# Transformer stack with pooling, differential and sparse attention, and product-key experts

A Trainium2 kernel in Tile, and a series of changes to it. Each change is traced through the code, then its result is given.

The kernel runs 256 tokens as two tiles of 128 rows through several mixing layers, feed-forward blocks and a product-key expert layer, keeping the residual in `xt`. Weights stream in by DMA, and `split_one` divides those without a `call` into a float32r high and low part, so that `mm3` forms their products with three matmuls. Python generators such as `proj_cols`, `select` and `out_proj_k` are stepped in turn, and `pipeline` staggers the stages of the attention units, so that projections fill the gaps between scores, softmax, transposes and value products. PSUM tiles come from the rings `mm`, `tr` and `sm`, while SBUF pools are opened and closed layer by layer. Tile tracks which instructions touch each tile and places the waits between engines and on slot reuse.

## The inputs

The reference program's inputs, by name, type and shape:

~~~text
x: float32 [1, 256, 1024]
mem: float32 [1, 256, 1024]
norm_g: float32 [2, 3, 1024]
ffn_w_up: float32 [2, 2, 1024, 5632]
ffn_w_down: float32 [2, 2, 2816, 1024]
mem_norm_g: float32 [1024]
mem_w_kv: float32 [2, 1024, 1024]
pool_w_in: float32 [1, 1024, 1536]
pool_w_group: float32 [1, 4, 256, 256]
pool_scale: float32 [1, 1024]
pool_w_out: float32 [1, 1536, 1024]
diff_w_in: float32 [1, 1024, 3584]
diff_lambda: float32 [1, 4, 64]
diff_norm_g: float32 [1, 128]
diff_w_out: float32 [1, 1536, 1024]
mlstm_w_in: float32 [0, 1024, 4616]
mlstm_conv_w: float32 [0, 4, 2048]
mlstm_gate_b: float32 [0, 2, 4]
mlstm_norm_g: float32 [0, 1024]
mlstm_w_out: float32 [0, 1536, 1024]
gla_w_in: float32 [0, 1024, 3600]
gla_gate_w2: float32 [0, 16, 512]
gla_gate_b: float32 [0, 512]
gla_norm_g: float32 [0, 1024]
gla_w_out: float32 [0, 1536, 1024]
final_norm_g: float32 [1024]
c_2: float32 [1, 1024]
w_ada_2: float32 [1, 1024, 6144]
b_ada_2: float32 [1, 6144]
norm_attn_2: float32 [1, 1024]
norm_ffn_2: float32 [1, 1024]
w_in_2: float32 [1, 1024, 3396]
w_out_2: float32 [1, 1024, 1024]
rel_bias_2: float32 [16, 32]
peer_wq_2: float32 [1, 1024, 2048]
peer_subkeys_2: float32 [1, 8, 2, 128, 128]
peer_u_2: float32 [1, 16384, 1024]
peer_v_2: float32 [1, 16384, 1024]
norm_final_2: float32 [1024]
~~~

## The kernel

This version passes the check below. Parts that the changes do not touch are left out, as marked.

~~~python
import itertools
import math
from contextlib import ExitStack
import concourse.bass as bass
import concourse.tile as tile
from concourse import mybir
from concourse._compat import with_exitstack
F32 = mybir.dt.float32
F32R = mybir.dt.float32r
BF16 = mybir.dt.bfloat16
I32 = mybir.dt.int32
U32 = mybir.dt.uint32
AF = mybir.ActivationFunctionType
OP = mybir.AluOpType
AX = mybir.AxisListType
PSUM = bass.MemoryType.PSUM
P = 128
D = 1024
S = 256
NT = S // P
NEG = -1e30
USED = -3e38
EPS = 1e-6
SUBLN_EPS = 1e-5
LAM_INIT = 0.8 - 0.6 * math.exp(-0.3 * 1)
BUCKET_STARTS = list(range(17)) + [23, 32, 46, 64, 91, 128, 182]
NE = 128
AHEAD = 78
FIRST = 52
GT = 16
GI = 8
class Split:
    def __init__(self, hi, lo):
        self.hi, self.lo = hi, lo
    def __getitem__(self, i):
        return self.hi[i], self.lo[i]
def pipeline(units, order):
    for tick in range(len(units) + max(d for _, d in order)):
        for s, d in order:
            if s is None:
                yield
                continue
            n = tick - d
            if 0 <= n < len(units) and s < len(units[n]):
                units[n][s]()
        yield
@with_exitstack
def kernel_body(ctx: ExitStack, tc: tile.TileContext, A, LAY, stop=None):
    nc = tc.nc
    ctx.enter_context(tc.manual_schedule())
    V, ACT, G, PE = nc.vector, nc.scalar, nc.gpsimd, nc.tensor
    def pool(name, bufs=1, **kw):
        return tc.tile_pool(name=name, bufs=bufs, reuse_waits="tile", **kw)
# ... lines 54 to 56 left out
    def pmm():
        return ps.tile([P, 512], F32, name="mm", tag="mm", bufs=4)
    def ptr():
        return ps.tile([P, 512], F32, name="tr", tag="tr", bufs=2)
    def psm():
        return ps.tile([P, 512], F32, name="sm", tag="sm", bufs=2)
    def small(shape, name, dt=F32, bufs=4):
        return cst.tile(shape, dt, name=name, tag=name, bufs=bufs)
    def row(ap, n=D, eng=None):
        r = cst.tile([P, n], F32, name="grow", tag="grow", bufs=2)
        (eng or G).dma_start(r, bass.AP(tensor=ap.tensor, offset=ap.offset, ap=[[0, P], [1, n]]))
        return r
    def dump(tiles):
        for t in range(NT):
            nc.sync.dma_start(A["out"][0, t * P:(t + 1) * P, :], tiles[t])
    xt = [cst.tile([P, D], F32, name=f"x{t}") for t in range(NT)]
    hT = Split(cst.tile([P, 8, S], F32R, name="hT_hi"), cst.tile([P, 8, S], F32R, name="hT_lo"))
    ident = cst.tile([P, P], F32, name="ident")
    mhalf = cst.tile([P, 16], F32, name="mhalf")
    ones = cst.tile([P, 1], F32, name="ones")
    junk = cst.tile([P, 512], BF16, name="junk")
    items = []
    st = {"load": 0, "split": 0, "use": 0, "nsplit": 0, "raw": {}, "s": {}}
    deferred = []
    cfg = {"raw": 5, "ahead": 4}
    CH = 1024
    wpool = ctx.enter_context(pool("wp", side="right"))
    wstack = ctx.enter_context(ExitStack())
    wpool2 = wstack.enter_context(pool("wp2", side="right"))
    def chunks(name):
        ap = A[name]
        for off, nk, w in LAY[name]:
            yield bass.AP(tensor=ap.tensor, offset=ap.offset + off, ap=[[nk * w, P], [1, nk * w]]), nk, w
    def add_weight(name, lo=0, hi=None):
        for ap, nk, w in list(chunks(name))[lo:hi]:
            items.append((ap, nk, w, None))
    def load_to(n):
        while st["load"] < min(n, len(items)):
            ap, nk, w = items[st["load"]][:3]
            if st["load"] < dense and st["load"] % 5 == 4:
                r = wpool2.tile([P, CH], F32, name="raw", tag="raw", bufs=1)
            else:
                r = wpool.tile([P, CH], F32, name="raw", tag="raw", bufs=4)
            nc.sync.dma_start(r[:, :nk * w], ap)
            st["raw"][st["load"]] = r
            st["load"] += 1
    def split_one():
        j = st["split"]
        load_to(j + cfg["raw"])
        _, nk, w, call = items[j][:4]
        n = nk * w
        r = st["raw"].pop(j)
        if call is not None:
            call(r[:, :n].rearrange("p (k w) -> p k w", w=w))
        else:
            p_ = wpool2 if j < dense and st["nsplit"] % 2 else wpool
            st["nsplit"] += 1
            hi = p_.tile([P, CH], F32R, name="whi", tag="whi", bufs=4)
            lo = p_.tile([P, CH], F32R, name="wlo", tag="wlo", bufs=4)
            ACT.activation(hi[:, :n], r[:, :n], AF.Copy)
            V.tensor_tensor(lo[:, :n], r[:, :n], hi[:, :n].bitcast(F32), op=OP.subtract)
            st["s"][j] = Split(hi[:, :n].rearrange("p (k w) -> p k w", w=w), lo[:, :n].rearrange("p (k w) -> p k w", w=w))
        st["split"] += 1
        load_to(j + 1 + cfg["raw"])
    def nextw():
        while items[st["use"]][3] is not None:
            st["use"] += 1
        j = st["use"]
        ahead, k = 0, j + 1
        while k < len(items) and ahead < cfg["ahead"]:
            ahead += items[k][3] is None
            k += 1
        while st["split"] < k:
            split_one()
        st["use"] += 1
        return st["s"].pop(j), items[j][1], items[j][2]
    def split_more(n):
        for _ in range(n):
            split_one()
    def fetch(n):
        got, k = [], 0
        for _ in range(n):
            c, nk, w = nextw()
            got += [(c, kk, k + kk) for kk in range(nk)]
            k += nk
        return got
    strip_hook = []
    def run_deferred():
        while deferred:
            deferred.pop(0)()
        for f in strip_hook:
            f()
    def mm3(out, a, b, start, stop):
        PE.matmul(out, a[0], b[0], start=start, stop=False)
        PE.matmul(out, a[0], b[1], start=False, stop=False)
        PE.matmul(out, a[1], b[0], start=False, stop=stop)
    def split_evac(dst, src, scale=None, dve=False):
        hi, lo = dst
        if scale is None:
            if dve:
                V.tensor_copy(hi, src)
            else:
                ACT.activation(hi, src, AF.Copy)
            V.tensor_tensor(lo, src, hi.bitcast(F32), op=OP.subtract)
        else:
            if dve:
                V.tensor_scalar(hi, src, scale, None, op0=OP.mult)
            else:
                ACT.activation(hi, src, AF.Copy, scale=scale)
            V.scalar_tensor_tensor(lo, src, scale, hi.bitcast(F32), op0=OP.mult, op1=OP.subtract)
    def rows_mm(p, act, got, t, c0, w, K):
        for c, k, kt in got:
            mm3(p, act[:, kt, t * P:(t + 1) * P], c[:, k, c0:c0 + w], kt == 0, kt == K - 1)
    def proj_row(act, n, before, w=512):
# ... lines 171 to 178 left out
        return out
    def proj_col(act, got, ct, out):
        for c, k, kt in got:
            mm3(out, c[:, k, ct * P:(ct + 1) * P], act[:, kt, :], kt == 0, kt == 7)
    def proj_cols(act, n, n_ct, evac):
        got = fetch(n)
        for c0 in range(0, n_ct, 2):
            p = pmm()
            m = min(2, n_ct - c0)
            for j in range(m):
                if j:
                    yield
                proj_col(act, got, c0 + j, p[:, j * S:(j + 1) * S])
            evac(c0, m, p[:, :m * S].rearrange("p (j t) -> p j t", t=S))
            yield
        run_deferred()
    def drain(*gens):
        for g in gens:
            for _ in g:
                pass
    def tr(out, in_):
        PE.transpose(out, in_, ident)
    def rsq(out, ss, n, eps):
        m = small([P, 16], "ms")
        w = ss.shape[1]
        V.tensor_scalar(m[:, :w], ss, 1.0 / n, eps, op0=OP.mult, op1=OP.add)
        G.tensor_tensor(out, m[:, :w], mhalf[:, :w], op=OP.pow)
    def sumsq(src, out, scale=1.0):
        ACT.activation(junk[:, :src.shape[1]], src, AF.Square, scale=scale, accum_out=out)
    class Norm:
        deep = False
        def __init__(self, g, eng=None):
            self.g = row(g, eng=eng)
            self.rstd = small([P, NT], "rstd", bufs=3)
            self.ss = small([P, NT, 2], "ssn", bufs=2)
            self.xg = {}
            self.late = []
        def pre(self, t, h, src=None, p=None):
            src = xt[t] if src is None else src
            xg = (p or cst).tile([P, 512], F32, name="xg", tag="xg", bufs=4 if p else 2)
# ... lines 219 to 222 left out
        def T(self, t, h, dst=None):
            xg = self.xg.pop((t, h))
            p = ptr()
            for k in range(4):
                tr(p[:, k * P:(k + 1) * P], xg[:, k * P:(k + 1) * P])
            split_evac((dst or hT)[:, h * 4:h * 4 + 4, t * P:(t + 1) * P], p.rearrange("p (k t) -> p k t", k=4))
        def stats(self, t):
            s1 = small([P, 1], "ss")
            V.tensor_tensor(s1, self.ss[:, t, 0:1], self.ss[:, t, 1:2], op=OP.add)
            rsq(self.rstd[:, t:t + 1], s1, D, EPS)
        def before(self, t):
# ... lines 234 to 237 left out
    class ModNorm:
        deep = True
        def __init__(self, i, g, hh):
            self.i = i
            self.g = row(g) if g is not None else None
            self.hh = hh
            self.ss = small([P, NT, 4], "ssm", bufs=2)
            self.t = {}
            self.keep, self.got = [], []
            j = 24 * i
            self.sh, self.sc = mod[:, j:j + 8], mod[:, j + 8:j + 16]
            self.a = None
# ... lines 250 to 269 left out
            def keep():
                V.scalar_tensor_tensor(xt[t], xt[t], r, self.g, op0=OP.mult, op1=OP.mult)
# ... lines 272 to 277 left out
        def realT(self, t):
# ... lines 279 to 282 left out
            for h in range(2):
# ... lines 284 to 286 left out
                f = cst.tile([P, 512], F32, name="xg", tag="xg", bufs=2)
# ... lines 288 to 300 left out
    def out_proj(act, K, groups, update, nxt, first=None):
# ... lines 302 to 326 left out
        nxt.late = [lambda: nxt.T(1, 1)]
    def out_proj_k(segs, update, nxt, tail=2, ahead=None):
        p = [[pmm() for _ in range(2)] for _ in range(NT)]
        n = len(segs)
        def mm(t, h, gis, gots):
            for gi in gis:
                act, k0 = segs[gi]
                for c, k, _ in gots[gi][h]:
                    mm3(p[t][h], act[:, k0 + k, t * P:(t + 1) * P], c[:, k, :], gi == 0 and k == 0, gi == n - 1 and k == 1)
        gots = {}
        for gi in range(n - tail):
            gots[gi] = [fetch(1), fetch(1)]
            for t in range(NT):
                for h in range(2):
                    mm(t, h, [gi], gots)
                if t:
                    run_deferred()
                yield
        was = dict(cfg)
        cfg.update(ahead=8 - 2 * tail)
        for gi in range(n - tail, n):
            gots[gi] = [fetch(1), fetch(1)]
        cfg.update(was)
        for t in range(NT):
            for h in range(2):
                cut = n - 1 if nxt.deep and t and h else n
                mm(t, h, range(n - tail, cut), gots)
                if cut < n:
                    was = dict(cfg)
                    cfg.update(ahead=0)
                    ahead.append(fetch(4))
                    nxt.realT(0)
                    mm(t, h, range(cut, n), gots)
                    if tail > 2:
                        split_more(1)
                update(t, h, p[t][h])
                nxt.pre(t, h)
                if not nxt.deep and (t or h):
                    nxt.T(*((0, 0), (0, 1), (1, 0))[2 * t + h - 1])
                if h:
                    nxt.stats(t)
                if cut < n:
                    ahead.append(fetch(4))
                    cfg.update(was)
                yield
        if not nxt.deep:
            nxt.late = [lambda: nxt.T(1, 1)]
    def half_add(t, h, p):
        s = xt[t][:, h * 512:(h + 1) * 512]
        V.scalar_tensor_tensor(s, p, 0.5, s, op0=OP.mult, op1=OP.add)
    def plain_add(t, h, p):
        s = xt[t][:, h * 512:(h + 1) * 512]
        V.tensor_tensor(s, p, s, op=OP.add)
    def ada_piece(b, r):
        blk, k0 = b // 4, 2 * (b % 4)
        if k0 == 0:
            st["acc"] = st["fp"].tile([P, 512], F32, name="acc", tag="acc", bufs=2)
# ... lines 384 to 392 left out
    def ada_sum(blk, acc):
        kind, h = blk // 2, blk % 2
        p = psm()
        if kind in (2, 5):
            PE.matmul(p[0:1, :], ones[:, 0:1], acc, start=True, stop=True)
            gr = st["fp"].tile([1, 512], F32, name="gr", tag="gr", bufs=1)
# ... lines 399 to 411 left out
    def ffn(n, nxt, stk):
        fp = stk.enter_context(pool("ffn"))
        st["fp"] = fp
        gT = Split(fp.tile([P, 22, S], F32R, name="gT_hi"), fp.tile([P, 22, S], F32R, name="gT_lo"))
        rb = fp.tile([P, S], F32, name="frb")
# ... lines 417 to 424 left out
        s0, g0 = (fp.tile([P, 2, S], F32, name=x, tag=x, bufs=2) for x in ("silu", "gate"))
# ... lines 426 to 430 left out
        for b in range(1, 11):
            s = fp.tile([P, 2, S], F32, name="silu", tag="silu", bufs=2)
            def evac(c0, m, p):
# ... lines 434 to 444 left out
                else:
                    g = fp.tile([P, 2, S], F32, name="gate", tag="gate", bufs=2)
# ... lines 447 to 457 left out
    XS = 128 ** -0.5
    def mem_units(sp, qT, rstd, kT, v, dst, tags):
        turn = itertools.cycle(tags)
        def make(hp, t):
            e = {}
            def s0():
                p = psm()
                pv = p.rearrange("p (j m) -> p j m", j=2)
                for j in range(2):
                    PE.matmul(pv[:, j], qT[:, 2 * hp + j, t * P:(t + 1) * P], kT[:, 2 * hp + j, :], start=True, stop=True)
                rs = small([P, 1], "xscale", bufs=4)
                V.tensor_scalar(rs, rstd[:, t:t + 1], XS, None, op0=OP.mult)
                mx, nb, sm, rc = (small([P, 2], x, bufs=6) for x in ("mx", "nb", "sum", "rc"))
                V.tensor_reduce(mx, pv, axis=AX.X, op=OP.max)
                V.tensor_scalar(nb, mx, rs, -1.0, op0=OP.mult, op1=OP.mult)
                ee = sp.tile([P, 2, S], F32, name="e", tag=next(turn), bufs=1)
                for j in range(2):
                    ACT.activation(ee[:, j], pv[:, j], AF.Exp, bias=nb[:, j:j + 1], scale=rs, accum_out=sm[:, j:j + 1])
                e["e"], e["s"], e["r"] = ee, sm, rc
            def s1():
                V.reciprocal(e["r"], e["s"])
                for j in range(2):
                    V.tensor_scalar(e["e"][:, j], e["e"][:, j], e["r"][:, j:j + 1], None, op0=OP.mult)
            def s2():
                p = ptr()
                for j in range(2):
                    for m in range(2):
                        i = 2 * j + m
                        tr(p[:, i * P:(i + 1) * P], e["e"][:, j, m * P:(m + 1) * P])
                e["p"] = sp.tile([P, 4, P], F32, name="pt", tag="pt", bufs=2)
                V.tensor_copy(e["p"], p.rearrange("p (i t) -> p i t", i=4))
            def s3():
                p = ptr()
                for j in range(2):
                    for m in range(2):
                        PE.matmul(p[:, j * P:(j + 1) * P], v[:, m, (2 * hp + j) * P:(2 * hp + j + 1) * P], e["p"][:, 2 * j + m, :],
                                  start=m == 0, stop=m == 1)
                split_evac(dst[:, 2 * hp:2 * hp + 2, t * P:(t + 1) * P], p[:, :2 * P].rearrange("p (j t) -> p j t", j=2), dve=True)
            return [s0, s1, s2, s3]
        return [make(hp, t) for hp in range(2) for t in range(NT)]
    def step(*gens):
        for g in gens:
            next(g, None)
    cols = cst.tile([P, 89], F32, name="cols")
    silc, bada, gains = cols[:, :8], cols[:, 8:56], [cols[:, 56:64], cols[:, 64:72]]
    mod = cst.tile([P, 48], F32, name="mod")
    gdram = dr.tile([2, D], F32, name="gdram")
# ... lines 505 to 508 left out
    KT, VV = {}, {}
    for l, p_ in ((1, kv1p), (0, kv0p)):
        KT[l] = p_.tile([P, 4, S], F32, name=f"kT{l}")
        VV[l] = p_.tile([P, 2, 512], F32, name=f"v{l}")
    memst = ExitStack()
    mp = memst.enter_context(pool("mem"))
    mt = [mp.tile([P, D], F32, name=f"mem{t}") for t in range(NT)]
# ... lines 516 to 560 left out
    tab = mp.tile([16, 32], F32, name="tab")
    G.dma_start(tab, A["rel_bias_2"])
    lp = mp.tile([P, 4, 64], F32, name="lp")
    G.dma_start(lp, bass.AP(tensor=A["diff_lambda"].tensor, offset=A["diff_lambda"].offset, ap=[[0, P], [64, 4], [1, 64]]))
    mT = Split(mp.tile([P, 8, S], F32R, name="mT_hi"), mp.tile([P, 8, S], F32R, name="mT_lo"))
# ... lines 566 to 568 left out
    def mem_T(t, h):
# ... lines 570 to 572 left out
        fs[t, h] = mp.tile([P, 4, P], F32, name="xg", tag="xg", bufs=4)
# ... lines 574 to 600 left out
    rb = mp.tile([P, S], F32, name="mrb")
# ... lines 602 to 624 left out
    rdram = dr.tile([16, 384], F32, name="rdram")
    rr = mp.tile([16, 384], F32, name="rr")
# ... lines 627 to 640 left out
    with pool("pl") as sp:
        cat = Split(sp.tile([P, 12, S], F32R, name="cat_hi"), sp.tile([P, 12, S], F32R, name="cat_lo"))
        pb = sp.tile([P, 4, 384], F32, name="poolB")
        G.dma_start(pb, A["pool_band"])
        psc = cols[:, 72:80]
        u = [sp.tile([P, D], F32, name=f"u{t}") for t in range(NT)]
        qT = sp.tile([P, 4, S], F32, name="xq")
# ... lines 648 to 702 left out
    with pool("df") as sp:
        cat = Split(sp.tile([P, 12, S], F32R, name="cat_hi"), sp.tile([P, 12, S], F32R, name="cat_lo"))
        nd = sp.tile([P, S], F32, name="nd")
        G.dma_start(nd, A["neg_dist"])
        v = sp.tile([P, NT, D], F32, name="v")
        qx = sp.tile([P, 4, S], F32, name="xq")
        q = [sp.tile([P, 4, S], F32, name="q", tag=f"q{b}", bufs=1) for b in range(2)]
        k = [sp.tile([P, 4, S], F32, name="k", tag=f"k{b}", bufs=1) for b in range(2)]
        rb = sp.tile([P, S], F32, name="rb")
        oh = {}
        def make(t, h):
            w = (t + 1) * P
            b = {}
            def s0():
                pc = []
                for c in range(2):
                    p = psm().rearrange("p (j s) -> p j s", j=2)
                    r = slice(c * 64, (c + 1) * 64)
                    for j in range(2):
                        PE.matmul(p[:, j, :w], q[h // 4][r, h % 4 + j, t * P:(t + 1) * P], k[h // 4][r, h % 4 + j, :w], start=True, stop=True)
                    pc.append(p)
                es, rcs, mxs, nbs, sms = [], [], [], [], []
                for c in range(2):
                    e = sp.tile([P, 2, S], F32, name="e", tag="e", bufs=6)
                    for j in range(2):
                        V.scalar_tensor_tensor(e[:, j, :w], nd[:, S - w:], 8.0 * 2.0 ** -(h + j + 1), pc[c][:, j, :w],
                                               op0=OP.mult, op1=OP.add)
                    es.append(e)
                for c in range(2):
                    e = es[c]
                    mx, nb, sm, rc = (small([P, 2], x, bufs=6) for x in ("mx", "nb", "sum", "rc"))
                    V.tensor_reduce(mx, e[:, :, :w], axis=AX.X, op=OP.max)
                    V.tensor_scalar(nb, mx, -0.125, None, op0=OP.mult)
                    for j in range(2):
                        ACT.activation(e[:, j, :w], e[:, j, :w], AF.Exp, bias=nb[:, j:j + 1], scale=0.125, accum_out=sm[:, j:j + 1])
                    sms.append(sm)
                    rcs.append(rc)
                b["e"], b["sm"], b["rc"] = es, sms, rcs
            def s1():
                es, rcs = b["e"], b["rc"]
                V.reciprocal(rcs[0], b["sm"][0])
                V.reciprocal(rcs[1], b["sm"][1])
                V.tensor_scalar(rcs[1], rcs[1], nlam, None, op0=OP.mult)
                for j in range(2):
                    V.tensor_scalar(es[1][:, j, :w], es[1][:, j, :w], rcs[1][:, j:j + 1], None, op0=OP.mult)
                for j in range(2):
                    V.scalar_tensor_tensor(es[0][:, j, :w], es[0][:, j, :w], rcs[0][:, j:j + 1], es[1][:, j, :w],
                                           op0=OP.mult, op1=OP.add)
            def s2():
                es = b["e"]
                p = ptr()
                n = 2 * (t + 1)
                for j in range(2):
                    for m in range(t + 1):
                        i = j * (t + 1) + m
                        tr(p[:, i * P:(i + 1) * P], es[0][:, j, m * P:(m + 1) * P])
                pt = sp.tile([P, 4, P], F32, name="pt", tag="pt", bufs=2)
                V.tensor_copy(pt[:, :n, :], p[:, :n * P].rearrange("p (m t) -> p m t", t=P))
                b["p"] = pt
            def s3():
                if h % 4 == 0:
                    oh[t, h // 4] = sp.tile([P, 4, P], F32, name="ov", tag="ov", bufs=2)
                ov = oh[t, h // 4]
                o = ptr()
                for j in range(2):
                    hh = h + j
                    for m in range(t + 1):
                        PE.matmul(o[:, j * P:(j + 1) * P], b["p"][:, j * (t + 1) + m, :], v[:, m, hh * P:(hh + 1) * P],
                                  start=m == 0, stop=m == t)
                ACT.activation(ov[:, h % 4:h % 4 + 2, :], o[:, :2 * P].rearrange("p (h d) -> p h d", h=2), AF.Copy)
                if h % 4 == 2:
                    b["ss"] = small([P, 4], "oss")
                    for j in range(4):
                        sumsq(ov[:, j], b["ss"][:, j:j + 1])
# ... lines 777 to 791 left out
        def v_part(h):
            got = fetch(4)
            for t in range(NT):
                n4.before(t)
                p = pmm()
                rows_mm(p, hT, got[:4], t, 0, 512, 8)
                yield
                rows_mm(p, hT, got[4:], t, 0, 512, 8)
                ACT.activation(v[:, t, h * 512:(h + 1) * 512], p, AF.Copy, scale=n4.rstd[:, t:t + 1])
                if t:
                    run_deferred()
                yield
        drain(v_part(0))
        rbb = bcast_rows(rb, n4.rstd)
        def qk(dst):
            return proj_cols(hT, 4, 4, lambda c0, m, p: V.tensor_tensor(dst[:, c0:c0 + m, :], p, rbb, op=OP.mult))
# ... lines 808 to 814 left out
        for i, _ in enumerate(pipeline(units, [(5, 6), (1, 2), (4, 4), (None, 0), (6, 6), (0, 0), (3, 3), (2, 2)])):
            for _ in range(counts[i] if i < len(counts) else 1):
                step(fill)
        drain(o)
    kv1.close()
    if stop == "diff":
        return dump(xt)
    s2st = ctx.enter_context(ExitStack())
    stp = s2st.enter_context(pool("strip", side="right"))
    strip = stp.tile([P, 16, S], F32, name="strip")
    tmst = ctx.enter_context(ExitStack())
    tmp_ = tmst.enter_context(pool("flip", side="right"))
    def strips():
        flip = tmp_.tile([P, P], F32, name="flip")
        G.iota(flip, pattern=[[1, P]], base=0, channel_multiplier=1, allow_small_or_imprecise_dtypes=True)
        V.tensor_scalar(flip, flip, float(P - 1), None, op0=OP.is_equal)
        rs = {}
        for b in range(9):
            if b < 8:
                rs[b] = tmp_.tile([P, 2, S], F32, name="rs", tag="rs", bufs=2)
                nc.scalar.dma_start(rs[b], bass.AP(tensor=rdram.tensor, offset=rdram.offset + b * 2 * 384,
                                                   ap=[[1, P], [384, 2], [1, S]]))
            def turn(b=b - 1):
                p = psm()
                PE.matmul(p, flip, rs.pop(b).rearrange("p h j -> p (h j)"), start=True, stop=True)
                ACT.activation(strip[:, 2 * b:2 * b + 2, :], p.rearrange("p (h j) -> p h j", h=2), AF.Copy)
            yield turn if b else lambda: None
    todo_strips = strips()
# ... lines 843 to 847 left out
    def m1_make(fp):
        return ModNorm(0, A["final_norm_g"], lambda t: fp.tile([P, D], F32, name="hh", tag="hh", bufs=2))
# ... lines 850 to 858 left out
    mvp = [pmm() for _ in range(NT)]
    iqp, ixp = pmm(), psm()
    rows_mm(mvp[0], hT, gotv[:6], 0, 0, 512, 8)
    m1.finish()
# ... lines 863 to 865 left out
    ixs = cst.tile([P, 512], F32, name="xg", tag="xg", bufs=2)
    ACT.activation(ixs[:68, :S], ixp[:68, :S], AF.Copy)
    proj_col(hT, got, 0, iqp[:, :S])
    idx = []
    for t in range(NT):
        idx.append(psm())
        PE.transpose(idx[t][:, :68], ixs[:68, t * P:(t + 1) * P], ident[:68, :68])
    proj_col(hT, got, 1, iqp[:, S:])
    rows_mm(mvp[1], hT, gotv, 1, 0, 512, 8)
    fst.close()
    class Gated:
        def __init__(self, g):
            self.g = g
        def __call__(self, t, h, p):
            s = slice(h * 512, (h + 1) * 512)
            tmp = cst.tile([P, 512], F32, name="xg", tag="xg", bufs=2)
            V.tensor_tensor(tmp, p, self.g[:, s], op=OP.mult)
            V.tensor_tensor(xt[t][:, s], xt[t][:, s], tmp, op=OP.add)
    atst = ctx.enter_context(ExitStack())
    sp = atst.enter_context(pool("at"))
    fut = sp.tile([P, S], F32, name="fut")
    nc.scalar.dma_start(fut, A["neg_dist"])
    iqT = sp.tile([P, 2, S], F32, name="iqT")
    ikT = sp.tile([P, S], F32, name="ikT")
    iw = sp.tile([P, NT, 4], F32, name="iw")
    M = sp.tile([P, NT, S], F32, name="M")
    yA = Split(sp.tile([P, 4, S], F32R, name="yA_hi"), sp.tile([P, 4, S], F32R, name="yA_lo"))
    yB = Split(hT.hi[:, 4:8, :], hT.lo[:, 4:8, :])
    aq = sp.tile([P, 8, S], F32, name="aq", tag="aq", bufs=1)
    ak = sp.tile([P, 8, S], F32, name="ak", tag="ak", bufs=1)
    av = sp.tile([P, NT, D], F32, name="av")
    iks = []
    for t in range(NT):
        p = idx[t]
        if t == 0:
            ACT.activation(av[:, t, :512], mvp[t], AF.Copy)
        V.tensor_scalar(iw[:, t], p[:, 64:68], 0.5, None, op0=OP.mult)
        ss, ri = small([P, 1], "ss"), small([P, 1], "r2")
        sumsq(p[:, :64], ss)
        rsq(ri, ss, 64, EPS)
        iks.append(sp.tile([P, 2, 64], F32, name="ik", tag="ik", bufs=2))
        for j in range(2):
            V.tensor_scalar(iks[t][:, j], p[:, :64], ri, None, op0=OP.mult)
    ACT.activation(iqT, iqp.rearrange("p (j t) -> p j t", j=2), AF.Copy)
    split_more(4)
    ACT.activation(av[:, 1, :512], mvp[1], AF.Copy)
    V.tensor_scalar(fut, fut, NEG / 2, NEG, op0=OP.is_lt, op1=OP.mult)
    g1 = row(gdram[0])
    gb = row(A["b_ada_2"][0, 2048:3072])
    G.tensor_tensor(g1, g1, gb, op=OP.add)
    run_deferred()
    def select(t):
        w = (t + 1) * P
        sc = sp.tile([P, S], F32, name="score", tag="score", bufs=2)
        rel = {}
        for j in range(2):
            p = psm().rearrange("p (i s) -> p i s", i=2)
            r = slice(j * 64, (j + 1) * 64)
            for i in range(2):
                PE.matmul(p[:, i, :w], iqT[r, i, t * P:(t + 1) * P], ikT[r, :w], start=True, stop=True)
            rel[j] = sp.tile([P, 2, S], F32, name="rel", tag="rel", bufs=2)
            ACT.activation(rel[j][:, :, :w], p[:, :, :w], AF.Relu)
        for h in range(4):
# ... lines 929 to 932 left out
            else:
                V.scalar_tensor_tensor(sc[:, :w], x_, c, sc[:, :w], op0=OP.mult, op1=OP.add)
        V.tensor_tensor(sc[:, :w], sc[:, :w], fut[:, S - w:], op=OP.add)
        yield
        for i in range(8):
            m8 = small([P, 8], "m8")
            V.max(m8, sc[:, :w])
            V.match_replace(sc[:, :w], m8, sc[:, :w], USED)
            if i % 2:
# ... lines 942 to 944 left out
    def col_evac(dst, b):
        return lambda c0, m, p: ACT.activation(dst[:, 4 * b + c0:4 * b + c0 + m, :], p, AF.Copy)
    def v_part():
        got = fetch(4)
        for t in range(NT):
            p = pmm()
            rows_mm(p, hT, got[:4], t, 0, 512, 8)
            yield
            rows_mm(p, hT, got[4:], t, 0, 512, 8)
            ACT.activation(av[:, t, 512:], p, AF.Copy)
            if t:
                run_deferred()
            yield
    def make(t, g):
        w = (t + 1) * P
        b = {}
        def s0():
            pj = []
            for j in range(2):
                p = psm().rearrange("p (i s) -> p i s", i=2)
                r = slice(j * 64, (j + 1) * 64)
                for i in range(2):
                    ct = 2 * g + i
                    PE.matmul(p[:, i, :w], aq[r, ct, t * P:(t + 1) * P], ak[r, ct, :w], start=True, stop=True)
                pj.append(p)
            b["e"], b["s"] = [], []
            for j in range(2):
                bias = strip[:, 4 * g + j:4 * g + j + 3:2, S - w:]
                e = sp.tile([P, 2, S], F32, name="e", tag="e", bufs=6)
                V.scalar_tensor_tensor(e[:, :, :w], pj[j][:, :, :w], 0.125, bias, op0=OP.mult, op1=OP.add)
                b["e"].append(e)
            if g >= 2:
                for j in range(2):
                    e = b["e"][j][:, :, :w]
                    V.tensor_tensor(e, e, M[:, t, None, :w].to_broadcast([P, 2, w]), op=OP.add)
            for j in range(2):
                e = b["e"][j]
                mx, nb, sm = (small([P, 2], x, bufs=6) for x in ("mx", "nb", "sum"))
                V.tensor_reduce(mx, e[:, :, :w], axis=AX.X, op=OP.max)
                V.tensor_scalar(nb, mx, -1.0, None, op0=OP.mult)
                for i in range(2):
                    ACT.activation(e[:, i, :w], e[:, i, :w], AF.Exp, bias=nb[:, i:i + 1], accum_out=sm[:, i:i + 1])
                b["s"].append(sm)
        def s1():
            rcs = [small([P, 2], "rc", bufs=6) for _ in range(2)]
            for j in range(2):
                V.reciprocal(rcs[j], b["s"][j])
            for j in range(2):
                for i in range(2):
                    e = b["e"][j][:, i, :w]
                    V.tensor_scalar(e, e, rcs[j][:, i:i + 1], None, op0=OP.mult)
        def s2():
            n = 2 * (t + 1)
            b["p"] = []
            for j in range(2):
                p = ptr()
                for i in range(2):
                    for m in range(t + 1):
                        c = i * (t + 1) + m
                        tr(p[:, c * P:(c + 1) * P], b["e"][j][:, i, m * P:(m + 1) * P])
                pt = sp.tile([P, 4, P], F32, name="pt", tag="pt", bufs=4)
                V.tensor_copy(pt[:, :n, :], p[:, :n * P].rearrange("p (m t) -> p m t", t=P))
                b["p"].append(pt)
        def s3():
            p = psm()
            for i in range(2):
                for j in range(2):
                    h = 4 * g + 2 * i + j
                    for m in range(t + 1):
                        PE.matmul(p[j * 64:(j + 1) * 64, i * P:(i + 1) * P], av[:, m, h * 64:(h + 1) * 64],
                                  b["p"][j][:, i * (t + 1) + m, :], start=m == 0, stop=m == t)
            y, c = (yA, 2 * g) if g < 2 else (yB, 2 * g - 4)
            split_evac(y[:, c:c + 2, t * P:(t + 1) * P], p[:, :2 * P].rearrange("p (i t) -> p i t", i=2), dve=True)
        return [s0, s1, s2, s3]
    se = [select(0), select(1)]
    for i, _ in enumerate(itertools.chain(proj_cols(hT, 4, 4, col_evac(aq, 0)), proj_cols(hT, 4, 4, col_evac(ak, 0)))):
        if i == 0:
            for t in range(NT):
                q_ = ptr()
                tr(q_[:, :P], iks[t].rearrange("p a b -> p (a b)"))
                ACT.activation(ikT[:, t * P:(t + 1) * P], q_[:, :P], AF.Copy)
        else:
            step(*se)
    drain(*se)
    nhh = iter(("aq", "ak"))
    m2 = ModNorm(1, None, lambda t: sp.tile([P, D], F32, name="hh2", tag=next(nhh), bufs=1))
    o = out_proj_k([(yA, 0), (yA, 2), (yB, 0), (yB, 2)], Gated(g1), m2, 2, m2.got)
    fill = itertools.chain(proj_cols(hT, 4, 4, col_evac(aq, 1)), proj_cols(hT, 4, 4, col_evac(ak, 1)), v_part(), o)
    units = [make(t, g) for h in range(2) for t in range(NT) for g in (2 * h, 2 * h + 1)]
    counts = [1, 0] + [1] * 7 + [0, 2, 0, 1, 0, 2, 0, 1, 0, 2, 1, 0, 0]
    for n, _ in zip(counts, pipeline(units, [(1, 2), (None, 0), (3, 3), (2, 2), (0, 0)])):
        for _ in range(n):
            step(fill)
    drain(fill)
    if stop == "attn":
        return dump(xt)
    got = m2.got
    def q_rows(b, t):
        p = pmm()
        rows_mm(p, hT, got[b], t, 0, 512, 8)
        return p
# ... lines 1046 to 1051 left out
    v16 = [pq.tile([P, 16, 16], F32, name=f"v16{t}") for t in range(NT)]
    i16 = [pq.tile([P, 16, 16], U32, name=f"i16{t}") for t in range(NT)]
    q1st = ctx.enter_context(ExitStack())
    pq1 = q1st.enter_context(pool("pq1"))
    subk = pq1.tile([P, 16, P], F32, name="subk")
    nc.scalar.dma_start(subk, A["subk"])
    def top16(jobs):
        for r in range(2):
            a, b = 8 * r, 8 * r + 8
            for v_, i_, src in jobs:
                V.max(v_[:, a:b], src)
            for v_, i_, src in jobs:
                V.max_index(i_[:, a:b], v_[:, a:b], src)
# ... lines 1065 to 1067 left out
    jobs = []
    def pop():
        if jobs:
            top16(jobs.pop(0))
    def score(b, qT, t):
        p = ptr()
        for j in range(4):
            PE.matmul(p[:, j * P:(j + 1) * P], qT[:, j, t * P:(t + 1) * P], subk[:, 4 * b + j, :], start=True, stop=True)
        sc = pq.tile([P, 4, P], F32, name="sc", tag="sc", bufs=4)
        ACT.activation(sc, p.rearrange("p (j n) -> p j n", j=4), AF.Copy)
        jobs.append([(v16[t][:, 4 * b + j], i16[t][:, 4 * b + j], sc[:, j]) for j in range(4)])
    qr = {}
    def keep_rows(b, t, p):
        qr[b, t] = pq1.tile([P, 512], F32, name="qr", tag="qr", bufs=4)
        if t:
            ACT.activation(qr[b, t], p, AF.Copy)
        else:
            V.tensor_copy(qr[b, t], p)
    def turned():
        for b in range(2):
            qT = pq1.tile([P, 4, S], F32, name="pqT", tag="pqT", bufs=2)
            for t in range(NT):
                p = ptr()
                for j in range(4):
                    tr(p[:, j * P:(j + 1) * P], qr[b, t][:, j * P:(j + 1) * P])
                ACT.activation(qT[:, :, t * P:(t + 1) * P], p.rearrange("p (j t) -> p j t", j=4), AF.Copy)
                yield
                score(b, qT, t)
# ... lines 1096 to 1098 left out
    keep_rows(1, 0, q_rows(1, 0))
    step(tq)
    keep_rows(0, 1, q_rows(0, 1))
    split_more(4)
    step(tq)
    keep_rows(1, 1, q_rows(1, 1))
    step(tq)
    pop()
    late_scores = []
    for b in range(2, 4):
        if b == 3:
            cfg["ahead"] = 2
        qT = pq1.tile([P, 4, S], F32, name="pqU", tag="pqU", bufs=2)
        for i, _ in enumerate(proj_cols(hT, 4, 4, lambda c0, m, p: ACT.activation(qT[:, c0:c0 + m, :], p, AF.Copy))):
            step(tq)
            if b == 2:
                step(tq)
            if late_scores:
                late_scores.pop(0)()
            pop()
        late_scores = [lambda b=b, qT=qT, t=t: score(b, qT, t) for t in range(NT)]
    for f in late_scores:
# ... lines 1121 to 1124 left out
    dp = ctx.enter_context(pool("dq", side="right"))
    cfg.update(raw=4, ahead=2)
    act = {}
    apool = None
    def s_step():
        n = len(act)
        u, _, _ = nextw()
        p = psm()[:, :S]
        early = n % (AHEAD + 2) < FIRST
        act[n] = (dp if early else apool).tile([P, S], F32, name="act", tag="act", bufs=FIRST if early else AHEAD + 2 - FIRST)
        for k in range(8):
# ... lines 1136 to 1140 left out
    i1T = dp.tile([P, S], BF16, name="i1T")
    i2T = dp.tile([P, S], BF16, name="i2T")
    gp = dp.tile([P, 3, S], BF16, name="gp")
    io2 = dp.tile([P, P, 2], BF16, name="io2")
    G.iota(io2, pattern=[[1, P], [0, 2]], base=0, channel_multiplier=0, allow_small_or_imprecise_dtypes=True)
    io16 = pq2.tile([P, 16, 16], BF16, name="io16")
    G.iota(io16, pattern=[[1, 16], [0, 16]], base=0, channel_multiplier=0, allow_small_or_imprecise_dtypes=True)
    def route():
        for j_ in jobs:
# ... lines 1150 to 1152 left out
        for t in range(NT):
            ib.append(pq2.tile([P, 16, 16], BF16, name="ib", tag="ib", bufs=2))
            V.tensor_copy(ib[t], i16[t])
            cand = pq2.tile([P, 8, 256], F32, name="cand", tag="cand", bufs=2)
            vv = v16[t].rearrange("p (h s) k -> p h s k", s=2)
            V.tensor_tensor(cand.rearrange("p h (a b) -> p h a b", a=16), vv[:, :, 0, :, None].to_broadcast([P, 8, 16, 16]),
                            vv[:, :, 1, None, :].to_broadcast([P, 8, 16, 16]), op=OP.add)
            yield 2.6
            gs.append(pq2.tile([P, 8, 16], F32, name="gs", tag="gs", bufs=2))
            pos.append(pq2.tile([P, 8, 16], U32, name="pos", tag="pos", bufs=2))
# ... lines 1163 to 1165 left out
            fl.append(pq2.tile([P, 3, P], F32, name="fl", tag="fl", bufs=2))
            gv = fl[t][:, 2].rearrange("p (h k) -> p h k", h=8)
            V.tensor_tensor(gv, gs[t], gs[t][:, :, 0:1].to_broadcast([P, 8, 16]), op=OP.subtract)
            iv = ib[t].rearrange("p (h s) k -> p h s k", s=2)
            for s_ in range(2):
                pi = pq2.tile([P, 8, 16], U32, name="pi", tag="pi", bufs=2)
                V.tensor_scalar(pi, pos[t], 15 if s_ else 4, None, op0=OP.bitwise_and if s_ else OP.logical_shift_right)
                pb = pq2.tile([P, 8, 16], BF16, name="pb", tag="pb", bufs=2)
                V.tensor_copy(pb, pi)
                e = pq2.tile([P, 8, 16, 16], BF16, name="eq", tag="eq", bufs=2)
                V.tensor_tensor(e, io16[:, None].to_broadcast([P, 8, 16, 16]), pb[:, :, None, :].to_broadcast([P, 8, 16, 16]),
                                op=OP.is_equal)
                V.tensor_tensor(e, e, iv[:, :, s_, :, None].to_broadcast([P, 8, 16, 16]), op=OP.mult)
                yield 4.0
                for w in (8, 4, 2):
                    V.tensor_tensor(e[:, :, :w, :], e[:, :, :w, :], e[:, :, w:2 * w, :], op=OP.add)
                V.tensor_tensor(fl[t][:, s_].rearrange("p (h k) -> p h k", h=8), e[:, :, 0, :], e[:, :, 1, :], op=OP.add)
                yield 1.8
# ... lines 1184 to 1191 left out
        for t in range(NT):
# ... lines 1193 to 1198 left out
            r1 = pq2.tile([P, P], F32, name="r1", tag="r1", bufs=2)
# ... lines 1200 to 1216 left out
    NG = S // GT
    gall = dr.tile([NG, P, P * GT], F32, name="gall")
# ... lines 1219 to 1221 left out
    def pairs(x, ts):
        return x[:, ts].rearrange("p (g j) -> p g j", j=2)[:, :, None, :].to_broadcast([P, 4, P, 2])
    def g_onehot(bt):
        ts = slice(bt * 8, bt * 8 + 8)
        ind = io2[:, None].to_broadcast([P, 4, P, 2])
        B = gp1.tile([P, 4, P, 2], BF16, name="oh2", tag="oh2", bufs=2)
        V.tensor_tensor(B, ind, pairs(i2T, ts), op=OP.is_equal)
        e = gp1.tile([P, 4, P, 2], BF16, name="oh1", tag="oh1", bufs=1)
        V.tensor_tensor(e, ind, pairs(i1T, ts), op=OP.is_equal)
        a3 = []
        for c in range(3):
            a3.append(gp1.tile([P, 4, P, 2], BF16, name="a3", tag="a3", bufs=6))
# ... lines 1234 to 1245 left out
    def g_out(bt, ps_):
        g, o = bt * 8 // GT, bt * 8 % GT
        if o == 0:
            stage[g] = gp1.tile([P, P, GT], F32, name="stage", tag="stage", bufs=2)
# ... lines 1250 to 1274 left out
    GW = {}
    def g_load(b):
        GW[b] = gpool.tile([P, NG, GI, GT], F32, name="G", tag="G", bufs=2)
        nc.scalar.dma_start(GW[b], gall[:, :, GI * GT * b:GI * GT * (b + 1)].rearrange("g p (i t) -> p g i t", t=GT))
# ... lines 1279 to 1281 left out
    W = {}
    def w_step(n):
        wf = gpool.tile([P, S], F32, name="wf", tag="wf", bufs=3)
        V.tensor_tensor(wf.rearrange("p (g t) -> p g t", t=GT), act[n].rearrange("p (g t) -> p g t", t=GT), GW[n // GI][:, :, n % GI, :],
                        op=OP.mult)
        W[n] = Split(gpool.tile([P, S], F32R, name="wh", tag="wh", bufs=3), gpool.tile([P, S], F32R, name="wl", tag="wl", bufs=3))
# ... lines 1288 to 1331 left out
    def gated(t, h):
        gate(t, h, po[t][h])
        sumsq(xt[t][:, h * 512:(h + 1) * 512], fss[:, t, h:h + 1], D ** -0.5)
    def rms(t):
        V.scalar_tensor_tensor(fr[:, t:t + 1], fss[:, t, :1], EPS, fss[:, t, 1:], op0=OP.add, op1=OP.add)
        G.tensor_tensor(fr[:, t:t + 1], fr[:, t:t + 1], mhalf[:, :1], op=OP.pow)
# ... lines 1338 to 1344 left out
def _np_layout(inputs):
# ... lines 1346 to 1348 left out
    def pack(name, w, widths, kg=2, order=None):
        K = w.shape[0] // P
# ... lines 1351 to 1367 left out
    F = g["ffn_w_down"].shape[2]
# ... lines 1369 to 1405 left out
def build(nc, arrays, lay, stop=None):
    aps = {n: nc.dram_tensor(f"in_{n}_dram", a.shape, mybir.dt.from_np(a.dtype), kind="ExternalInput").ap()
           for n, a in arrays.items()}
    aps["out"] = nc.dram_tensor("out_0_dram", (1, S, D), F32, kind="ExternalOutput").ap()
# ... lines 1410 to 1420 left out
~~~

## The check

Each version is built for the chip and then run in the instruction-level simulator with its race detector on. The run must end, and the outputs must be finite and agree with the reference within bounds. A version can fail by a data race (a PSUM bank conflict among them), a semaphore race, a deadlock, NaN or inf, wrong values, a read of memory that it has not written, or a refusal by the build. The simulator fills memory that was never written with NaN and refuses most reads of bytes that still belong to an earlier tile. Tile gives a tile its slot at its first write; tiles of one tag take their slots in the order in which the code first writes them, while other ready work may be reordered; a deadlock over slots is found when the kernel is built.

## Change 1, to the kernel above

~~~diff
--- before.py
+++ after.py
@@ -957,62 +957,59 @@
             yield
     def make(t, g):
         w = (t + 1) * P
+        n = 2 * (t + 1)
         b = {}
+        parts = 2 if t else 1
+        heads = 4 // parts
         def s0():
-            pj = []
+            ps_ = [psm().rearrange("p (i s) -> p i s", i=2) for _ in range(2)]
             for j in range(2):
-                p = psm().rearrange("p (i s) -> p i s", i=2)
                 r = slice(j * 64, (j + 1) * 64)
                 for i in range(2):
-                    ct = 2 * g + i
-                    PE.matmul(p[:, i, :w], aq[r, ct, t * P:(t + 1) * P], ak[r, ct, :w], start=True, stop=True)
-                pj.append(p)
-            b["e"], b["s"] = [], []
-            for j in range(2):
-                bias = strip[:, 4 * g + j:4 * g + j + 3:2, S - w:]
-                e = sp.tile([P, 2, S], F32, name="e", tag="e", bufs=6)
-                V.scalar_tensor_tensor(e[:, :, :w], pj[j][:, :, :w], 0.125, bias, op0=OP.mult, op1=OP.add)
-                b["e"].append(e)
+                    PE.matmul(ps_[j][:, i, :w], aq[r, 2 * g + i, t * P:(t + 1) * P], ak[r, 2 * g + i, :w], start=True, stop=True)
+            mx, sm = (small([P, 4], x, bufs=6) for x in ("mx4", "sum4"))
+            b["e"], b["s"] = [], sm
+            for j, p in enumerate(ps_):
+                if t or j == 0:
+                    b["e"].append(sp.tile([P, 2, S], F32, name="e", tag="e", bufs=6).rearrange("p i (a s) -> p (i a) s", s=w))
+                V.scalar_tensor_tensor(b["e"][j] if t else b["e"][0][:, j:j + 3:2], p[:, :, :w], 0.125,
+                                       strip[:, 4 * g + j:4 * g + j + 3:2, S - w:], op0=OP.mult, op1=OP.add)
             if g >= 2:
-                for j in range(2):
-                    e = b["e"][j][:, :, :w]
-                    V.tensor_tensor(e, e, M[:, t, None, :w].to_broadcast([P, 2, w]), op=OP.add)
-            for j in range(2):
-                e = b["e"][j]
-                mx, nb, sm = (small([P, 2], x, bufs=6) for x in ("mx", "nb", "sum"))
-                V.tensor_reduce(mx, e[:, :, :w], axis=AX.X, op=OP.max)
-                V.tensor_scalar(nb, mx, -1.0, None, op0=OP.mult)
-                for i in range(2):
-                    ACT.activation(e[:, i, :w], e[:, i, :w], AF.Exp, bias=nb[:, i:i + 1], accum_out=sm[:, i:i + 1])
-                b["s"].append(sm)
+                for e in b["e"]:
+                    V.tensor_tensor(e, e, M[:, t, None, :w].to_broadcast([P, heads, w]), op=OP.add)
+            for k, e in enumerate(b["e"]):
+                c = k * heads
+                V.tensor_reduce(mx[:, c:c + heads], e, axis=AX.X, op=OP.max, negate=True)
+                for i in range(heads):
+                    ACT.activation(e[:, i], e[:, i], AF.Exp, bias=mx[:, c + i:c + i + 1], accum_out=sm[:, c + i:c + i + 1])
         def s1():
-            rcs = [small([P, 2], "rc", bufs=6) for _ in range(2)]
-            for j in range(2):
-                V.reciprocal(rcs[j], b["s"][j])
-            for j in range(2):
-                for i in range(2):
-                    e = b["e"][j][:, i, :w]
-                    V.tensor_scalar(e, e, rcs[j][:, i:i + 1], None, op0=OP.mult)
+            rc = small([P, 4], "rc4", bufs=6)
+            V.reciprocal(rc, b["s"])
+            for c in range(4):
+                e = b["e"][c // heads][:, c % heads]
+                if c < 2:
+                    V.tensor_scalar(e, e, rc[:, c:c + 1], None, op0=OP.mult)
+                else:
+                    ACT.activation(e, e, AF.Copy, scale=rc[:, c:c + 1])
         def s2():
-            n = 2 * (t + 1)
             b["p"] = []
-            for j in range(2):
+            for e in b["e"]:
                 p = ptr()
-                for i in range(2):
-                    for m in range(t + 1):
-                        c = i * (t + 1) + m
-                        tr(p[:, c * P:(c + 1) * P], b["e"][j][:, i, m * P:(m + 1) * P])
+                for c in range(4):
+                    i, m = divmod(c, t + 1)
+                    tr(p[:, c * P:(c + 1) * P], e[:, i, m * P:(m + 1) * P])
                 pt = sp.tile([P, 4, P], F32, name="pt", tag="pt", bufs=4)
-                V.tensor_copy(pt[:, :n, :], p[:, :n * P].rearrange("p (m t) -> p m t", t=P))
+                V.tensor_copy(pt, p.rearrange("p (m t) -> p m t", t=P))
                 b["p"].append(pt)
         def s3():
             p = psm()
             for i in range(2):
                 for j in range(2):
                     h = 4 * g + 2 * i + j
+                    pt, c = (b["p"][j], 2 * i) if t else (b["p"][0], 2 * i + j)
                     for m in range(t + 1):
                         PE.matmul(p[j * 64:(j + 1) * 64, i * P:(i + 1) * P], av[:, m, h * 64:(h + 1) * 64],
-                                  b["p"][j][:, i * (t + 1) + m, :], start=m == 0, stop=m == t)
+                                  pt[:, c + m, :], start=m == 0, stop=m == t)
             y, c = (yA, 2 * g) if g < 2 else (yB, 2 * g - 4)
             split_evac(y[:, c:c + 2, t * P:(t + 1) * P], p[:, :2 * P].rearrange("p (i t) -> p i t", i=2), dve=True)
         return [s0, s1, s2, s3]
@@ -1024,17 +1021,20 @@
                 tr(q_[:, :P], iks[t].rearrange("p a b -> p (a b)"))
                 ACT.activation(ikT[:, t * P:(t + 1) * P], q_[:, :P], AF.Copy)
         else:
-            step(*se)
-    drain(*se)
+            step(*(se if i == 1 else se[1:] if i == 7 else se[:1]))
     nhh = iter(("aq", "ak"))
     m2 = ModNorm(1, None, lambda t: sp.tile([P, D], F32, name="hh2", tag=next(nhh), bufs=1))
     o = out_proj_k([(yA, 0), (yA, 2), (yB, 0), (yB, 2)], Gated(g1), m2, 2, m2.got)
     fill = itertools.chain(proj_cols(hT, 4, 4, col_evac(aq, 1)), proj_cols(hT, 4, 4, col_evac(ak, 1)), v_part(), o)
     units = [make(t, g) for h in range(2) for t in range(NT) for g in (2 * h, 2 * h + 1)]
     counts = [1, 0] + [1] * 7 + [0, 2, 0, 1, 0, 2, 0, 1, 0, 2, 1, 0, 0]
-    for n, _ in zip(counts, pipeline(units, [(1, 2), (None, 0), (3, 3), (2, 2), (0, 0)])):
+    for i, (n, _) in enumerate(zip(counts, pipeline(units, [(1, 2), (None, 0), (3, 3), (2, 2), (0, 0)]))):
         for _ in range(n):
             step(fill)
+        if 1 <= i <= 4:
+            step(se[1])
+        elif i == 5:
+            drain(*se)
     drain(fill)
     if stop == "attn":
         return dump(xt)
~~~

The change packs the four heads of a `t == 0` unit into one `e` tile, shares `mx4`, `sum4` and `rc4` across heads, and spreads `select` into the unit pipeline. Two things are to be checked: whether `s3` reads each head from the `pt` slice where `s0` and `s2` put it, and whether `M[:, t]` is complete before `s0` of a unit with `g >= 2` reads it.

For `t == 0`, `w` is 128, so the single `e` tile is seen as four slices, and `b["e"][0][:, j:j + 3:2]` puts part `i` of `ps_[j]` into slice `2 * i + j`, with bias row `4 * g + 2 * i + j` of `strip`. The columns of `mx`, `sm` and `rc` carry the same number. In `s2`, `divmod(c, 1)` gives `(c, 0)`, so slice `c` of `pt` is slice `c` of `e` transposed, and `s3` reads `2 * i + j` for `h = 4 * g + 2 * i + j`. For `t == 1`, `divmod(c, 2)` fills slice `2 * i + m` of `b["p"][j]`, which is `c + m` in `s3`. Every head meets its own weights.

The units with `g >= 2` are numbers 4 to 7. `pipeline` yields twice a tick, and unit 4 runs `s0` in tick 4, after the loop body of pass `i == 8`. `drain(*se)` runs in pass `i == 5` and exhausts both generators. All that `select` issues therefore precedes these reads of `M`, and Tile orders the reads behind the writes.

Verdict: it passes the check.

Result: the version passed the check.

## Change 2, to the kernel above

~~~diff
--- before.py
+++ after.py
@@ -1010,9 +1010,10 @@
             for i in range(2):
                 for j in range(2):
                     h = 4 * g + 2 * i + j
+                    pt, c = (b["p"][j], 2 * i) if t else (b["p"][0], 2 * j + i)
                     for m in range(t + 1):
                         PE.matmul(p[j * 64:(j + 1) * 64, i * P:(i + 1) * P], av[:, m, h * 64:(h + 1) * 64],
-                                  b["p"][j][:, i * (t + 1) + m, :], start=m == 0, stop=m == t)
+                                  pt[:, c + m, :], start=m == 0, stop=m == t)
             y, c = (yA, 2 * g) if g < 2 else (yB, 2 * g - 4)
             split_evac(y[:, c:c + 2, t * P:(t + 1) * P], p[:, :2 * P].rearrange("p (i t) -> p i t", i=2), dve=True)
         return [s0, s1, s2, s3]
@@ -1024,8 +1025,7 @@
                 tr(q_[:, :P], iks[t].rearrange("p a b -> p (a b)"))
                 ACT.activation(ikT[:, t * P:(t + 1) * P], q_[:, :P], AF.Copy)
         else:
-            step(*se)
-    drain(*se)
+            step(*(se if i == 1 else se[1:] if i == 7 else se[:1]))
     nhh = iter(("aq", "ak"))
     m2 = ModNorm(1, None, lambda t: sp.tile([P, D], F32, name="hh2", tag=next(nhh), bufs=1))
     o = out_proj_k([(yA, 0), (yA, 2), (yB, 0), (yB, 2)], Gated(g1), m2, 2, m2.got)
~~~

The change makes `s3` read all heads of a `t == 0` unit from `b["p"][0]`, steps the `select` generators on a new schedule, and removes `drain(*se)`. Two things are to be checked: whether `M[:, t]` is written before `s0` of a unit with `g >= 2` reads it, and whether `s2` has written every slice of `b["p"][0]` that `s3` reads.

`units` numbers the units 0 to 7, and `pipeline` runs `s0` of unit 4, the first with `g >= 2`, in tick 4. `se[0]` is stepped at `i` 1 to 6. `se[1]` is stepped only at 1 and 7, and the first of these stops at the `yield` ahead of its eight rounds. With `drain(*se)` removed, `select(1)` gets no more than these two advances. What that leaves of `M[:, 1]` is first read by unit 6 in tick 6. Unit 0 reaches `s3` in tick 3, and its `p` must be evacuated before the two-slot `sm` ring can serve unit 6, so `s3` is met first.

For unit 0, `t` is 0 and `n` is 2. `s2` writes only `pt[:, :n, :]`, slices 0 and 1 of four, in the first `pt` tiles of the `at` pool. The first matmul of `s3` reads slice 0. The second, at `i = 0, j = 1`, reads slice `2 * j + i`, which is 2. `s2` has not written those bytes, and they still belong to a tile of a pool closed earlier, such as `hh`.

Verdict: it reads memory that it has not written, or goes out of bounds.

Result: the version read memory that it had not written, or went out of bounds.

~~~text
RuntimeError: Attempt to read data for sbuf tensor pt_11630 (id: 1641) accessed memory that's potentially conflicting with
  - hh_10806 (line 849, id: 1510)
~~~

## Change 3, to the kernel above

~~~diff
--- before.py
+++ after.py
@@ -1010,9 +1010,10 @@
             for i in range(2):
                 for j in range(2):
                     h = 4 * g + 2 * i + j
+                    pt, c = (b["p"][j], 2 * i) if t else (b["p"][0], 2 * i + j)
                     for m in range(t + 1):
                         PE.matmul(p[j * 64:(j + 1) * 64, i * P:(i + 1) * P], av[:, m, h * 64:(h + 1) * 64],
-                                  b["p"][j][:, i * (t + 1) + m, :], start=m == 0, stop=m == t)
+                                  pt[:, c + m, :], start=m == 0, stop=m == t)
             y, c = (yA, 2 * g) if g < 2 else (yB, 2 * g - 4)
             split_evac(y[:, c:c + 2, t * P:(t + 1) * P], p[:, :2 * P].rearrange("p (i t) -> p i t", i=2), dve=True)
         return [s0, s1, s2, s3]
~~~

The change makes `s3` read all four heads of a `t == 0` unit from `b["p"][0]` at slice `2 * i + j`, and leaves the `t == 1` indexing equivalent. Two things are to be checked: whether slice `c + m` of `pt` lies within the `pt[:, :n, :]` that `s2` writes, and whether it holds the weights of the head `h` used to slice `av`.

Unit 0 has `t == 0`, so `n = 2 * (t + 1)` is 2, and `s2` makes one `pt` tile for each `j` and copies only `pt[:, :n, :]`, slices 0 and 1 of four. These are the first `pt` tiles of the `at` pool, opened after `fst.close()`, so slices 2 and 3 have no earlier writer in this pool. The new `s3` takes `b["p"][0]` and slice `2 * i + j`, with `m` only 0. The pairs `(i, j)` run `(0, 0)`, `(0, 1)`, `(1, 0)`, `(1, 1)` and read slices 0, 1, 2 and 3. The third matmul leaves the written part, and its bytes still belong to a tile of an earlier pool, such as `hh` from `m1_make`.

As for heads, `b["p"][0]` holds `j = 0` only: slice 0 is head `4 * g` and slice 1 is head `4 * g + 2`. At `(0, 1)` the code pairs slice 1 with `h = 4 * g + 1`, a second fault. That read is of written data and shows only when outputs are compared, so the read of slice 2 stops the simulator first.

Verdict: it reads memory that it has not written, or goes out of bounds.

Result: the version read memory that it had not written, or went out of bounds.

~~~text
RuntimeError: Attempt to read data for sbuf tensor pt_11649 (id: 1647) accessed memory that's potentially conflicting with
  - hh_10806 (line 849, id: 1510)
~~~
